# A change to a kernel

A Trainium2 kernel in raw Bass. Each change is traced through the code before it is run; then its result is given, and at the end why.

## The inputs

From the reference program:

~~~python
D_MODEL = 2048
BATCH = 1
SEQ = 256
DEPTH = 2
DEC_BATCH = 8
DEC_SEQ = 1
PAST_LEN = 256
PAGE_SIZE = 128
HS = 64
D_A = D_MODEL // 2
H_A = D_A // HS
R_W = 64
R_A = 64
R_V = 32
GN_EPS = 64e-5
HD = 64
D_B = D_MODEL // 2
H_B = D_B // HD
G_KV = 4
R_Q = H_B // G_KV
KV_W = G_KV * HD
CMP_LEN = 32
CMP_STRIDE = 16
CMP_HID = 128
SEL_LEN = 64
N_TOP = 16
WIN = 512
Q_BLOCK = 32
NUM_BUCKETS = 32
MAX_DIST = 128
SCALE = HD ** -0.5
A_COLS = 4 * D_A + R_W + R_A
B_COLS = 2 * D_B + 6 * KV_W + 3 * H_B
IN_COLS = A_COLS + B_COLS + 2 * D_MODEL
ALPHA = (2 * DEPTH) ** 0.25
BETA = (8 * DEPTH) ** -0.25
LN_EPS = 1e-5
NEG = -1e30
kernel_name = 'hybrid_rwkv7_nsa_decoder_step'
~~~

The reference program's inputs, by name, type and shape:

~~~text
x_prompt: float32 [1, 256, 2048]
x_sample: float32 [8, 1, 2048]
cache_kv: float32 [2, 20, 128, 4, 4, 64]
cache_win_kv: float32 [2, 8, 256, 2, 4, 64]
state_wkv: float32 [2, 8, 16, 64, 64]
state_shift: float32 [2, 8, 4224]
page_table: int32 [8, 2]
w_in: float32 [2, 2048, 11952]
mu_shift: float32 [2, 4224]
rw_w0: float32 [2, 1024]
rw_w2: float32 [2, 64, 1024]
rw_a0: float32 [2, 1024]
rw_a2: float32 [2, 64, 1024]
rw_kk: float32 [2, 1024]
rw_ka: float32 [2, 1024]
rw_rk: float32 [2, 16, 64]
rw_gn_g: float32 [2, 1024]
rw_gn_b: float32 [2, 1024]
rw_v0: float32 [1, 1024]
rw_v1: float32 [1, 1024, 32]
rw_v2: float32 [1, 32, 1024]
cmp_w1: float32 [2, 2, 2048, 128]
cmp_b1: float32 [2, 2, 128]
cmp_w2: float32 [2, 2, 128, 64]
cmp_b2: float32 [2, 2, 64]
rel_bias: float32 [32, 16]
w_up_a: float32 [2, 1024, 2048]
w_up_b: float32 [2, 1024, 2048]
w_out: float32 [2, 2048, 2048]
ln_g: float32 [2, 2048]
ln_b: float32 [2, 2048]
~~~

## The kernel

This version passes the check below. Parts that the changes do not touch are left out, as marked.

~~~python
import math
from contextlib import ExitStack
import numpy as np
import concourse.bass as bass
from concourse import mybir
F32 = mybir.dt.float32
I32 = mybir.dt.int32
ALU = mybir.AluOpType
ACT = mybir.ActivationFunctionType
AX = mybir.AxisListType
P = 128
D = 2048
KT = D // P
SEQ, NB = 256, 8
T = SEQ + NB
DEPTH = 2
HD = 64
NG, NH = 4, 16
R0, K0, V0, LO, Z0 = 0, 8, 16, 24, 25
Q0, KV0, GL, ZB0 = 33, 41, 53, 54
A_TILES = 33
H_TILES = 62
C = 64
NCH = SEQ // C
NPAIR = 8
LEVELS = 5
NBLK = 15
NSQ = NB + 1
KEYS = SEQ + 1
A_COLS = 4224
GL_COL = 6784
TAIL_COL = GL_COL + 48
NEG = -1e30
ALPHA = (2 * DEPTH) ** 0.25
LN_EPS, GN_EPS = 1e-5, 64e-5
DECAY = -math.exp(-0.5)
SCALE = HD ** -0.5
MU, PW0, PA0, PKK, PKA, PRK, PGG, PGB, PV0 = 0, 33, 41, 49, 57, 65, 73, 81, 89
LNG, LNB, CB1, B2K = 97, 113, 129, 131
N_PAR = 132
OM, W0H, A0H, V0H, KA1 = 0, 33, 41, 49, 57
N_DER = 65
IDENT, ONES, BLOCK, STRICT, INCL, LV0 = 0, 1, 2, 3, 4, 5
N_MATS = 11
SEL_W = 98 + P
SELT_C = N_MATS * P + SEQ + 2 + SEL_W
MASK_C = SELT_C + 2 * P
N_CONST = MASK_C + NB * NB
TILES = ([("lo", LO)] + [("v", V0 + i) for i in range(8)] + [("k", K0 + i) for i in range(8)] + [("r", R0 + i) for i in range(8)]
         + [("z", Z0 + i) for i in range(8)] + [("kv", KV0 + i) for i in range(12)] + [("gl", GL)] + [("q", Q0 + i) for i in range(8)]
         + [("zb", ZB0 + i) for i in range(8)] + [("ga", i) for i in range(16)] + [("gb", i) for i in range(16)]
         + [("up", i) for i in range(16)] + [("out", i) for i in range(16)])
N_TILES = len(TILES)
FIRST = {}
for number, (kind, _) in enumerate(TILES):
    FIRST.setdefault(kind, number)
BEHIND = {"low": 12, "bon": 6, "a1": 4, "tok": 10, "x2": 3}
BEHIND.update({f"y{j}": 2 for j in range(1, LEVELS + 1)})
BEHIND.update({f"z{j}": 4 for j in range(1, LEVELS + 1)})
for chunk in range(NCH):
    BEHIND.update({f"r{chunk}": 2, f"u{chunk}": 2, f"s{chunk}": 3})
def plan():
    upto = {}
    for L in range(DEPTH):
        first = L * N_TILES * KT
        m = upto[L, "start"] = first + (FIRST["r"] + 1) * KT
        m = upto[L, "ss"] = m + 10
        m = upto[L, "bc"] = m + 10
        for hp in range(NPAIR):
            m = upto[L, hp, "need"] = max(m, first + (FIRST["r"] + hp + 1) * KT)
            for name, n in BEHIND.items():
# ... lines 72 to 75 left out
        upto[L, "out"] = first + N_TILES * KT
    return upto
UPTO = plan()
def bucket(d):
    if d < 16:
        return max(d, 0)
    return min(31, 16 + int(math.log(d / 16) / math.log(8) * 16 + 1e-9))
def constants():
    p = np.arange(P)
    same = (p[:, None] // C) == (p[None, :] // C)
    strict = same & (p[:, None] < p[None, :])
    incl = same & (p[:, None] <= p[None, :])
    lv = []
    for m in (1, 2, 4, 8, 16, 32):
        lv.append((p[:, None] // (2 * m) == p[None, :] // (2 * m)) & (p[:, None] % (2 * m) < m) & (p[None, :] % (2 * m) >= m))
    mats = [np.eye(P), np.full((P, P), 1.0), same, strict, incl] + lv
    scan = np.tile((np.arange(SEQ) % C != 0)[None], (P, 1))
    rows = np.stack([p >= 31, p >= 0], 1)
    sel = np.arange(SEL_W)[None, :] == 98 + p[:, None] // HD
    selt = np.concatenate([(p[:, None] % 32) == 2 * v + p[None, :] // HD for v in range(2)], 1)
    mask = np.tile(np.eye(NB).reshape(1, NB * NB), (P, 1))
    parts = mats + [scan, rows, sel, selt, mask]
    return np.concatenate([np.asarray(m, np.float32) for m in parts], 1)
class Steps:
    def __init__(self, sem, rounds):
        self.sem, self.value, self.passed, self.names = sem, {}, [0], []
        for it, names in enumerate(rounds):
            for name in names.split():
                self.names.append((it, name))
                self.value[it, name] = len(self.names)
            self.passed.append(len(self.names))
        self.k = 0
    def done(self, ins, it, name):
        assert self.names[self.k] == (it, name), ((it, name), self.names[self.k])
        self.k += 1
        ins.then_inc(self.sem, 1)
def hybrid_trunk(nc, ins, outs):
# ... lines 113 to 115 left out
    with ExitStack() as ctx:
        def sb(name, shape, dt=F32):
            return ctx.enter_context(nc.sbuf_tensor(name, shape, dt))
        def sem(name):
            return ctx.enter_context(nc.semaphore(name))
        XT = sb("XT", [P, KT, T])
        H = sb("H", [P, H_TILES, T])
        WT = sb("WT", [P, 2, KT, P])
        CM = sb("CM", [P, N_CONST])
        PICK = sb("PICK", [48, 48])
        TOEP = sb("TOEP", [P, NH, 2 * P])
        BS = sb("BS", [NH, KEYS + NBLK])
        PT = sb("PT", [P, DEPTH, N_PAR])
        PD = sb("PD", [P, DEPTH, N_DER])
        SHT = sb("SHT", [P, DEPTH, A_TILES, NB])
        SHO = sb("SHO", [P, A_TILES, NB + 1])
        VF = sb("VF", [P, 8, T])
        VT = sb("VT", [P, 3, 4 * P])
        GT = sb("GT", [P, 2, 48])
        GS = sb("GS", [NH, 3, NB])
        KCT = sb("KCT", [P, 2, NSQ * NBLK])
        KNVC = sb("KNVC", [P, NSQ * 4 * HD])
        KN = KNVC[:, 0:8 * T].rearrange("p (t n) -> p t n", n=T)
        VC = KNVC[0:NBLK, :].rearrange("p (s n) -> p s n", n=4 * HD)
# ... lines 140 to 143 left out
        PAGES = sb("PAGES", [1, 2 * NB], I32)
        ARENA_N = 11860
        ARENA = sb("ARENA", [P, ARENA_N])
        used = [0]
        def fresh():
            used[0] = 0
        def take(rows, *shape):
            n = int(np.prod(shape))
            a = ARENA[0:rows, used[0]:used[0] + n]
            used[0] += n
            assert used[0] <= ARENA_N, used
            if len(shape) == 2:
                a = a.rearrange("p (a b) -> p a b", b=shape[1])
            if len(shape) == 3:
                a = a.rearrange("p (a b c) -> p a b c", b=shape[1], c=shape[2])
            return a
        PB = ctx.enter_context(nc.psum_tensor("PB", [P, 8, 512], F32))
        def cm(i, n=1):
            return CM[:, i * P:(i + n) * P]
        SCAN = CM[:, N_MATS * P:N_MATS * P + SEQ]
        ROWOK = CM[:, N_MATS * P + SEQ:N_MATS * P + SEQ + 1]
        ident = cm(IDENT)
        def to_row(k):
            at = SELT_C - SEL_W + 98 - (32 * (k % 4) + 2 * (k // 4))
            return CM[:, at:at + P]
        def from_row(k):
            j, v = k % 4, k // 4
            return slice(32 * j, 32 * j + 32), CM[32 * j:32 * j + 32, SELT_C + v * P:SELT_C + v * P + P]
        MASK = CM[0:NH, MASK_C:MASK_C + NB * NB].rearrange("p (b n) -> p b n", n=NB)
        fresh()
        TLO, VV1, SQ = take(P, T), take(32, T), take(P, 8, T)
        RN = take(P, T)
        used[0] -= 9 * T
        TH, XX = ARENA[:, used[0]:used[0] + 3 * T].rearrange("p (a b) -> p a b", b=T), take(P, 8, P)
        LW, AV, CS = take(P, T), take(P, 2, T), take(P, SEQ)
        GP, GI = take(P, NCH, C + 1), take(P, SEQ)
        TMP, BB, KP, RK, VS = (take(P, T) for _ in range(5))
        KF = RK
        AR = take(P, NCH, 2, C)
        BT, KTT, BC, KC = (take(P, SEQ) for _ in range(4))
        LT, RB, AK, RKK, YY = (take(P, 4, P) for _ in range(5))
        LM = take(P, 4, P)
        TOK = take(P, 3, 2, P)
        RS, US = take(P, 2, C), take(P, 2, C)
        ST = take(P, 2, P)
        SV = take(P, 6, C)
        fresh()
        S4, M4 = take(P, C, C), take(P, C, C)
        VEC, SA, YS, YS2 = take(P, 6, C), take(P, C), take(P, C), take(C, P)
        fresh()
        SQG, TZ, GNR = take(P, 8, T), take(P, 8, T), take(P, T)
        fresh()
        CTX = take(P, NSQ, NG, P)
        W1D, W2 = take(P, 16, P), take(P, HD)
        HX, HY, HT = take(P, 2, 270), take(P, 2, 270), take(P, 2, 270)
        SG = take(48, T)
        fresh()
        QS, KD, KCD, VG, VCG = take(P, 2, T), take(P, 2, SEQ), take(P, 16), take(P, 4, HD), take(NBLK, HD)
        SS, SC, NM, RSM, RR, CG = take(P, 2, 3 * P), take(P, 2, 16), take(P, 2, 3), take(P, 2, 3), take(P, 2, 3), take(P, 2, 3)
        PTS, PCT = take(P, 2, 3 * P), take(NBLK, SEQ)
        SVB, SVW = take(P, 4, 256), take(P, 4, 256)
        KTS, QALL, QBD = take(P, 4, 2, KEYS), take(P, 32, NB), take(P, 2, NH)
        SAS, SCS, VCB, KCB = take(NH, 2, KEYS), take(NH, 16), take(NBLK, 256), take(P, 2, NBLK)
        NMS, RSS, RRS, CGS = take(NH, 3), take(NH, 3), take(NH, 3), take(NH, 3)
        SNEW = take(NH, 2, NB)
        PTT, PNT, PCC, OALL = take(P, 64), take(NB, 32), take(NBLK, NH), take(P, 32, NB)
        fresh()
        LSQ, LST = take(P, KT, T), take(P, T)
# ... lines 212 to 222 left out
        S = {}
        def steps(phase, rounds, **engines):
            for e, names in engines.items():
                S[phase + "_" + e] = Steps(sem(phase + "_" + e), [names(i) if callable(names) else names for i in range(rounds)])
        lv = range(1, LEVELS + 1)
        ch = range(NCH)
        steps("par", 1, v="om half ka")
        steps("low", DEPTH, v="kk sq max rs kn kn2", a=lambda L: "lo" + (" vv" if L else "") + " sqrt", t=lambda L: ("vv " if L else "") + "ss bc bc2")
        steps("rw", DEPTH * NPAIR,
              t="low bon a1 tok x2 " + " ".join(f"y{j} z{j}" for j in lv) + " " + " ".join(f"r{c} u{c} o{c} s{c}" for c in ch),
              a="th exp sv tok x2 " + " ".join(f"y{j}" for j in lv) + " " + " ".join(f"r{c} u{c} o{c}" for c in ch),
              v=lambda it: ("lw one gate cum " + ("vd vg vm " if it >= NPAIR else "") + "kb kf kp rk at rt bt kt bc kc bon lt rb ak rkk x0 x1 lm1 "
                            + " ".join(f"lm{j + 1} z{j}" for j in range(1, LEVELS)) + f" z{LEVELS} st " + " ".join(f"s{c}" for c in ch)))
        steps("mix", DEPTH, a="tanh v gates pick", t="v0 v1 v2 v3 gates pick", v="gate")
        steps("mixv", DEPTH, a="v0 v1 v2")
        steps("rs", DEPTH, t="vec y", v="vec m1 sa w m2 s1 m3 s2 m4 y y2 out")
        steps("gn", DEPTH, t="mu mu2 var bc bc2", v="yc yc2 eps rs yn yn2 aff bon sz out", a="sq sq2 sqrt tanh")
        steps("cm", DEPTH * 2, a="ctx th", t="h out", v="x x2 x3 x4 g out")
        steps("ap", DEPTH * 2, a=" ".join(f"stg{e} " + " ".join(f"exp{e}{j} pt{e}{j}" for j in range(4)) for e in range(2)),
              t=" ".join(f"sc{e}{j} pt{e}{j} o{e}{j}" for e in range(2) for j in range(4)),
# ... lines 243 to 250 left out
        def on(eng, key, it, name):
            eng.wait_ge(S[key].sem, S[key].value[it, name])
        def before(eng, key, it):
            if S[key].passed[it]:
                eng.wait_ge(S[key].sem, S[key].passed[it])
        def mark(key, it, ins, name):
            S[key].done(ins, it, name)
        def projected(eng, L, kind, i=0):
            n = L * N_TILES + FIRST[kind] + i
            eng.wait_ge(tile_out[n % 2], n // 2 + 1)
        def all_projected(eng, L, kind, i):
            n = L * N_TILES + FIRST[kind] + i
            eng.wait_ge(tile_out[n % 2], n // 2 + 1)
            eng.wait_ge(tile_out[1 - n % 2], (n - 1) // 2 + 1)
        def a_tile(L, kind, t):
            return VF[:, t - V0, :] if kind == "v" and L == 0 else H[:, t, :]
        block = ctx.enter_context(nc.Block())
        @block.sync
        def _(sp):
            for q in range(4):
                sp.dma_start(XT[:, 4 * q:4 * q + 4, :], x_t[:, 4 * q:4 * q + 4, :]).then_inc(d_x[q], 16)
            for n in range(DEPTH * N_TILES):
                L, i = divmod(n, N_TILES)
                s, u = n % 2, n // 2
                if u:
                    sp.wait_ge(tile_done[s], u)
                for half in range(2):
                    sp.dma_start(WT[:, s, 8 * half:8 * half + 8, :], w_all[L, i, :, 8 * half:8 * half + 8, :]).then_inc(w_in_slot[s][half], 16)
        @block.gpsimd
        def _(po):
            def dma(out, in_, s):
                po.dma_start(out, in_).then_inc(s, 16)
# ... lines 283 to 294 left out
            for L in range(DEPTH):
# ... lines 296 to 309 left out
                on(po, "rw_a", (L + 1) * NPAIR - 1, f"o{NCH - 1}")
                po.wait_ge(st_wkv, (L + 1) * NPAIR * 32)
                dma(S4[:, :, :], states[L], d_state)
                on(po, "rs_v", L, "s2")
# ... lines 314 to 341 left out
            po.wait_ge(st_win, DEPTH * 16)
            po.wait_ge(st_wkv, DEPTH * NPAIR * 32)
            po.wait_ge(st_swkv, DEPTH * 16)
        @block.tensor
        def _(pe):
            mm, tr = nc.tensor.matmul, nc.tensor.transpose
            at = [0]
            def transpose(out, in_):
                return tr(out, in_, ident[0:in_.shape[0], 0:in_.shape[0]])
            def project(*place):
                while at[0] < UPTO[place]:
                    n, k = divmod(at[0], KT)
                    L, i = divmod(n, N_TILES)
                    kind, t = TILES[i]
                    s, u = n % 2, n // 2
                    if k == 0:
                        pe.wait_ge(w_in_slot[s][0], 16 * (u + 1))
                        if u:
                            pe.wait_ge(tile_out[s], u)
                        if kind == "lo" and L:
                            on(pe, "ln_v", L - 1, "aff")
                        if kind == "out" and t < 2:
                            all_projected(pe, L, "up", 15)
                    if n == 0 and k % 4 == 0:
                        pe.wait_ge(d_x[k // 4], 16)
                    if k == 8:
                        pe.wait_ge(w_in_slot[s][1], 16 * (u + 1))
                    m, bank, start, stop = P, 6 + s, k == 0, k == KT - 1
                    if kind == "up":
                        x = H[:, (Z0 if k < 8 else ZB0 - 8) + k, :]
                        bank, start, stop = (6 if k < 8 else 4) + s, k % 8 == 0, k % 8 == 7
                    elif kind == "out":
                        x = H[:, k, :]
                    else:
                        x = XT[:, k, :]
                        m = 48 if kind == "gl" else P
                    ins = mm(PB[0:m, bank, 0:T], WT[:, s, k, 0:m], x, start=start, stop=stop)
                    if k == KT - 1:
                        ins.then_inc(tile_done[s], 1)
                    at[0] += 1
            for L in range(DEPTH):
                project(L, "start")
                if L == 0:
                    pe.wait_ge(d_const, 80)
                if L:
                    all_projected(pe, L, "v", 7)
                    before(pe, "ln_v", L)
# ... lines 389 to 397 left out
                for k in range(6):
                    rows, sel = from_row(k)
                    ins = mm(PB[:, k, 0:T], sel, RN[rows, :], start=True, stop=True)
                mark("low_t", L, ins, "bc")
                project(L, "bc")
                on(pe, "low_v", L, "kn")
                for k in range(6, 8):
# ... lines 405 to 407 left out
                for hp in range(NPAIR):
                    it = L * NPAIR + hp
                    def wait(*pairs):
                        for key, name in pairs:
                            on(pe, key, it, name)
# ... lines 413 to 417 left out
                    else:
                        on(pe, "rw_a", it - 1, f"o{NCH - 1}")
                        on(pe, "rw_v", it - 1, f"s{NCH - 1}")
                    cols = slice(hp * P, hp * P + P)
                    mm(PB[:, 0, 0:T], WA2[0:C, cols], TLO[0:C, :], start=True, stop=True)
                    ins = mm(PB[:, 1, 0:T], WA2[C:P, cols], TLO[C:P, :], start=True, stop=True)
                    if L:
                        ins = mm(PB[:, 2, 0:T], V2W[:, cols], VV1[:, :], start=True, stop=True)
                    mark("rw_t", it, ins, "low")
                    project(L, hp, "low")
                    wait(("rw_v", "rk"), ("rw_a", "th"))
                    mark("rw_t", it, mm(PB[:, 0, 0:T], cm(BLOCK), RK[:, :], start=True, stop=True), "bon")
                    project(L, hp, "bon")
                    wait(("rw_v", "kt"),)
                    for src, bank in ((BT, 2), (KTT, 4)):
                        for q in range(4):
                            a, p = q // 2, q % 2
                            ra = slice(a * C, a * C + C)
                            ins = mm(PB[:, bank + a, p * 256:p * 256 + 256], src[ra, p * P:p * P + P],
                                     AR[ra, 2 * p:2 * p + 2].rearrange("p c a n -> p (c a n)"), start=True, stop=True)
                    mark("rw_t", it, ins, "a1")
                    project(L, hp, "a1")
                    wait(("rw_v", "bon"),)
                    vs = VS if L else VF[:, hp, :]
                    for i, src in enumerate((vs, BC, KC)):
                        for p in range(2):
                            ins = transpose(PB[:, 1 - i // 2, (i % 2) * 256 + p * P:(i % 2) * 256 + p * P + P], src[:, p * P:p * P + P])
                    mark("rw_t", it, ins, "tok")
                    project(L, hp, "tok")
                    wait(("rw_v", "x1"),)
                    for q in range(4):
                        ins = transpose(PB[:, 2, q * P:q * P + P], XX[:, 2 * q + 1, :])
                    mark("rw_t", it, ins, "x2")
                    project(L, hp, "x2")
                    for j in lv:
                        wait(("rw_v", f"lm{j}" if j == 1 else f"z{j - 1}"))
                        if j == 1:
                            wait(("rw_a", "x2"))
                        for q in range(4):
                            ins = mm(PB[:, 3, q * P:q * P + P], LM[:, q, :], XX[:, 2 * q, :], start=True, stop=True)
                        mark("rw_t", it, ins, f"y{j}")
                        project(L, hp, f"y{j}")
                        wait(("rw_a", f"y{j}"),)
                        for q in range(4):
                            if j < LEVELS:
                                mm(PB[:, 4 + q // 2, (q % 2) * 256:(q % 2) * 256 + P], XX[:, 2 * q + 1, :], YY[:, q, :],
                                   start=True, stop=True)
                            ins = mm(PB[:, 4 + q // 2, (q % 2) * 256 + P:(q % 2) * 256 + 2 * P], YY[:, q, :], XX[:, 2 * q + 1, :],
                                     start=True, stop=True)
                        mark("rw_t", it, ins, f"z{j}")
                        project(L, hp, f"z{j}")
                    wait(("rw_a", "tok"), ("rw_v", "st"))
                    for c in ch:
                        p, b = c // 2, C * (c % 2)
                        rb = slice(b, b + C)
                        if c:
                            wait(("rw_v", f"s{c - 1}"))
                        mm(PB[rb, 0, 0:P], AR[:, c, 0, :], ST[:, c % 2, :], start=True, stop=True)
                        for a in range(2):
                            q = 2 * a + p
                            ins = mm(PB[rb, 0, a * C:a * C + C], AK[rb, q, b:b + C], TOK[rb, 0, p, a * C:a * C + C],
                                     start=False, stop=True, skip_group_check=True)
                        mark("rw_t", it, ins, f"r{c}")
                        project(L, hp, f"r{c}")
                        wait(("rw_a", f"r{c}"))
                        for a in range(2):
                            ins = mm(PB[rb, 1, a * C:a * C + C], XX[rb, 2 * (2 * a + p) + 1, b:b + C], RS[rb, a, :],
                                     start=True, stop=True)
                        mark("rw_t", it, ins, f"u{c}")
                        project(L, hp, f"u{c}")
                        wait(("rw_a", f"u{c}"))
                        mm(PB[:, 2, 0:C], ST[:, c % 2, :], AR[:, c, 1, :], start=True, stop=True)
                        for a in range(2):
                            ra, q = slice(a * C, a * C + C), 2 * a + p
                            mm(PB[ra, 2, 0:C], US[rb, a, :], RB[rb, q, b:b + C], start=False, stop=False, skip_group_check=True)
                            ins = mm(PB[ra, 2, 0:C], TOK[rb, 0, p, a * C:a * C + C], RKK[rb, q, b:b + C], start=False, stop=True,
                                     skip_group_check=True)
                        mark("rw_t", it, ins, f"o{c}")
                        for a in range(2):
                            ra = slice(a * C, a * C + C)
                            mm(PB[ra, 3, 0:C], TOK[rb, 1, p, a * C:a * C + C], US[rb, a, :], start=True, stop=False)
                            ins = mm(PB[ra, 3, 0:C], TOK[rb, 2, p, a * C:a * C + C], TOK[rb, 0, p, a * C:a * C + C],
                                     start=False, stop=True)
                        mark("rw_t", it, ins, f"s{c}")
                        project(L, hp, f"s{c}")
                project(L, "mixers")
                on(pe, "rw_a", (L + 1) * NPAIR - 1, f"o{NCH - 1}")
                on(pe, "rw_v", (L + 1) * NPAIR - 1, f"s{NCH - 1}")
                for n, t in enumerate((6, 7, 10, 11)):
                    projected(pe, L, "kv", t)
                    if n:
# ... lines 509 to 512 left out
                    mark("mix_t", L, ins, f"v{n}")
                on(pe, "mix_v", L, "gate")
                for t in range(2):
                    ins = transpose(PB[:, 4, t * 48:t * 48 + 48], SG[:, t * P:t * P + P])
# ... lines 517 to 657 left out
        def _(sc):
            act = nc.scalar.activation
            at = [0]
            def copy(out, in_):
                return act(out, in_, ACT.Copy)
            def take_out(*place):
                while (at[0] + 1) * KT <= UPTO[place]:
                    n = at[0]
                    L, i = divmod(n, N_TILES)
                    kind, t = TILES[i]
                    s, u = n % 2, n // 2
                    at[0] += 1
                    if kind in ("up", "out"):
                        continue
                    sc.wait_ge(tile_done[s], u + 1)
                    psum = PB[:, 6 + s, 0:T]
                    if kind in ("lo", "v", "k", "r", "z"):
                        if kind == "lo" and L == 0:
                            on(sc, "par_v", 0, "om")
                        act(a_tile(L, kind, t), psum, ACT.Copy, scale=PD[:, L, OM + t:OM + t + 1]).then_inc(scaled, 1)
                    elif kind in ("kv", "q", "zb"):
                        copy(H[:, t, :], psum).then_inc(tile_out[s], 1)
                    elif kind == "gl":
                        copy(H[0:48, t, :], PB[0:48, 6 + s, 0:T]).then_inc(tile_out[s], 1)
                    else:
                        if kind == "gb" and t == 0:
                            sc.wait_ge(st_kv, 16 * (L + 1))
                        act(H[:, t if kind == "ga" else Q0 + t, :], psum, ACT.Tanh, scale=0.5).then_inc(tile_out[s], 1)
            for L in range(DEPTH):
# ... lines 687 to 699 left out
                for hp in range(NPAIR):
                    it = L * NPAIR + hp
                    def wait(*pairs):
                        for key, name in pairs:
                            on(sc, key, it, name)
# ... lines 705 to 710 left out
                    for i, col in enumerate((W0H, A0H, V0H)[:2 + L]):
                        ins = act(TH[:, i, :], PB[:, i, 0:T], ACT.Tanh, bias=PD[:, L, col + hp:col + hp + 1], scale=0.5)
                    mark("rw_a", it, ins, "th")
                    wait(("rw_v", "cum"), ("rw_v", "one"))
                    act(GP[:, :, 1:C + 1], CS.rearrange("p (c n) -> p c n", n=C), ACT.Exp)
                    act(GI[:, :], CS[:, :], ACT.Exp, scale=-1.0)
                    ins = act(SV[:, 1, hp * 8:hp * 8 + 8], LW[:, SEQ:T], ACT.Exp)
                    mark("rw_a", it, ins, "exp")
                    wait(("rw_v", "kp"))
                    vs = VS if L else VF[:, hp, :]
                    copy(SV[:, 0, hp * 8:hp * 8 + 8], H[:, hp, SEQ:T])
                    copy(SV[:, 2, hp * 8:hp * 8 + 8], KP[:, SEQ:T])
                    copy(SV[:, 3, hp * 8:hp * 8 + 8], vs[:, SEQ:T])
                    copy(SV[:, 4, hp * 8:hp * 8 + 8], KN[:, hp, SEQ:T])
                    mark("rw_a", it, copy(SV[:, 5, hp * 8:hp * 8 + 8], BB[:, SEQ:T]), "sv")
                    take_out(L, hp, "low")
                    take_out(L, hp, "bon")
                    take_out(L, hp, "a1")
                    wait(("rw_t", "tok"))
                    copy(TOK[:, 0:2].rearrange("p a b n -> p (a b n)"), PB[:, 1, :])
                    mark("rw_a", it, copy(TOK[:, 2].rearrange("p b n -> p (b n)"), PB[:, 0, 0:SEQ]), "tok")
                    take_out(L, hp, "tok")
                    wait(("rw_t", "x2"))
                    mark("rw_a", it, copy(XX[:, 0:8:2, :], PB[:, 2, :].rearrange("p (q n) -> p q n", n=P)), "x2")
                    take_out(L, hp, "x2")
                    for j in lv:
                        wait(("rw_t", f"y{j}"))
                        mark("rw_a", it, copy(YY.rearrange("p q n -> p (q n)"), PB[:, 3, :]), f"y{j}")
                        take_out(L, hp, f"y{j}")
                        take_out(L, hp, f"z{j}")
                    for c in ch:
                        rb = slice(C * (c % 2), C * (c % 2) + C)
                        wait(("rw_t", f"r{c}"))
                        mark("rw_a", it, copy(RS[rb].rearrange("p a n -> p (a n)"), PB[rb, 0, 0:P]), f"r{c}")
                        take_out(L, hp, f"r{c}")
                        wait(("rw_t", f"u{c}"))
                        mark("rw_a", it, copy(US[rb].rearrange("p a n -> p (a n)"), PB[rb, 1, 0:P]), f"u{c}")
                        take_out(L, hp, f"u{c}")
                        wait(("rw_t", f"o{c}"))
                        mark("rw_a", it, copy(H[:, hp, c * C:c * C + C], PB[:, 2, 0:C]), f"o{c}")
                        take_out(L, hp, f"s{c}")
                take_out(L, "mixers")
                projected(sc, L, "gl")
                before(sc, "rw_t", (L + 1) * NPAIR)
                before(sc, "rw_v", (L + 1) * NPAIR)
                mark("mix_a", L, act(SG[:, :], H[0:48, GL, :], ACT.Tanh, scale=0.5), "tanh")
                if L:
# ... lines 758 to 842 left out
        def _(ve):
            tt, ts, stt = nc.vector.tensor_tensor, nc.vector.tensor_scalar, nc.vector.scalar_tensor_tensor
            cp, red, recip = nc.vector.tensor_copy, nc.vector.tensor_reduce, nc.vector.reciprocal
            at, mixed = [0], [0]
            def spread(a, *shape):
                return a.broadcast_to(list(shape))
            def mix(*place):
                while (at[0] + 1) * KT <= UPTO[place]:
                    n = at[0]
                    L, i = divmod(n, N_TILES)
                    kind, t = TILES[i]
                    s, u = n % 2, n // 2
                    at[0] += 1
                    if kind not in ("lo", "v", "k", "r", "z"):
                        continue
                    mixed[0] += 1
                    mu = PT[:, L, MU + t:MU + t + 1]
                    dest = a_tile(L, kind, t)
                    ve.wait_ge(scaled, mixed[0])
                    cp(SHO[:, t, :], PB[:, 6 + s, SEQ - 1:T])
                    stt(dest[:, 1:SEQ], PB[:, 6 + s, 0:SEQ - 1], mu, dest[:, 1:SEQ], ALU.mult, ALU.add)
                    stt(dest[:, SEQ:T], SHT[:, L, t, :], mu, dest[:, SEQ:T], ALU.mult, ALU.add).then_inc(tile_out[s], 1)
# ... lines 865 to 869 left out
            for L in range(DEPTH):
                def own(key, name):
                    on(ve, key, L, name)
# ... lines 873 to 892 left out
                for hp in range(NPAIR):
                    it = L * NPAIR + hp
                    def wait(*names):
                        for n in names:
                            key, name = n if isinstance(n, tuple) else ("rw_v", n)
                            on(ve, key, it, name)
                    def v(name, ins):
                        mark("rw_v", it, ins, name)
                    def par(col):
                        return PT[:, L, col + hp:col + hp + 1]
                    q4 = lambda a: a.rearrange("p (c n) -> p c n", n=C)
# ... lines 904 to 906 left out
                    projected(ve, L, "r", hp)
                    wait(("rw_a", "th"))
                    if hp:
                        on(ve, "rw_t", it - 1, f"s{NCH - 1}")
# ... lines 911 to 914 left out
                    v("gate", ts(AV[:, 0:1 + L, :], TH[:, 1:2 + L, :], 0.5, 0.5, ALU.mult, ALU.add))
                    wait("lw")
                    v("cum", nc.vector.tensor_tensor_scan(CS[:, :], SCAN, LW[:, 0:SEQ], 0.0, ALU.mult, ALU.add))
                    wait("gate")
                    if L:
                        v("vd", tt(TMP[:, :], VF[:, hp, :], H[:, hp + V0, :], ALU.subtract))
                        wait("vd")
                        v("vg", tt(TMP[:, :], TMP[:, :], AV[:, 1, :], ALU.mult))
                        wait("vg")
                        v("vm", tt(VS[:, :], H[:, hp + V0, :], TMP[:, :], ALU.add))
                    v("kb", tt(BB[:, :], KN[:, hp, :], AV[:, 0, :], ALU.mult))
                    v("kf", ts(KF[:, :], AV[:, 0, :], par(PKA), PD[:, L, KA1 + hp:KA1 + hp + 1], ALU.mult, ALU.add))
                    wait("kf")
                    v("kp", tt(KP[:, :], kk, KF[:, :], ALU.mult))
                    wait("kp")
                    v("rk", stt(RK[:, :], rr, par(PRK), KP[:, :], ALU.mult, ALU.mult))
                    wait(("rw_a", "exp"))
                    v("at", stt(AR[:, :, 0, :], q4(KN[:, hp, 0:SEQ]), -1.0, GP[:, :, 0:C], ALU.mult, ALU.mult))
                    v("rt", tt(AR[:, :, 1, :], q4(H[:, hp, 0:SEQ]), GP[:, :, 1:C + 1], ALU.mult))
                    v("bt", tt(BT[:, :], BB[:, 0:SEQ], GI[:, :], ALU.mult))
                    v("kt", tt(KTT[:, :], KP[:, 0:SEQ], GI[:, :], ALU.mult))
                    wait("kt")
                    last_decay = spread(GP[:, :, C:C + 1], P, NCH, C)
                    v("bc", tt(q4(BC), q4(BT), last_decay, ALU.mult))
                    v("kc", tt(q4(KC), q4(KTT), last_decay, ALU.mult))
                    wait(("rw_t", "bon"))
                    v("bon", tt(H[:, hp + K0, :], PB[:, 0, 0:T], vs, ALU.mult))
                    mix(L, hp, "low")
                    mix(L, hp, "bon")
                    m4 = lambda m: cm(m).rearrange("p (c n) -> p c n", n=C).unsqueeze(1)
                    o4 = lambda a: a.rearrange("p q (c n) -> p q c n", n=C)
                    wait(("rw_t", "a1"))
                    def masked(out, bank, x, m):
                        for q in range(2):
                            src = PB[:, bank + q, :].rearrange("p (a c x n) -> p x a c n", a=2, x=2, n=C)[:, x]
                            ins = tt(o4(out[:, 2 * q:2 * q + 2]), src, spread(m4(m), P, 2, 2, C), ALU.mult)
                        return ins
                    v("lt", masked(LT, 2, 0, STRICT))
                    v("rb", masked(RB, 2, 1, INCL))
                    v("ak", masked(AK, 4, 0, STRICT))
                    v("rkk", masked(RKK, 4, 1, INCL))
                    wait("lt")
                    xt = XX[:, 1:8:2, :]
                    v("x0", tt(xt, LT[:, :, :], spread(cm(LV0).unsqueeze(1), P, 4, P), ALU.mult))
                    wait("x0")
                    v("x1", tt(xt, xt, spread(ident.unsqueeze(1), P, 4, P), ALU.add))
                    v("lm1", tt(LM[:, :, :], LT[:, :, :], spread(cm(LV0 + 1).unsqueeze(1), P, 4, P), ALU.mult))
                    mix(L, hp, "a1")
                    mix(L, hp, "tok")
                    mix(L, hp, "x2")
                    for j in range(1, LEVELS + 1):
                        wait(("rw_t", f"y{j}"))
                        if j < LEVELS:
                            v(f"lm{j + 1}", tt(LM[:, :, :], LT[:, :, :], spread(cm(LV0 + j + 1).unsqueeze(1), P, 4, P), ALU.mult))
                        mix(L, hp, f"y{j}")
                        wait(("rw_t", f"z{j}"))
                        if j > 1:
                            wait(f"z{j - 1}")
                        else:
                            wait(("rw_a", "x2"))
                        z = PB[:, 4:6, :].rearrange("p h (q n) -> p (h q) n", n=P)
                        if j < LEVELS:
                            v(f"z{j}", tt(XX[:, :, :], XX[:, :, :], z, ALU.add))
                        else:
                            v(f"z{j}", tt(xt, xt, z[:, 1:8:2, :], ALU.add))
                        mix(L, hp, f"z{j}")
                    if it:
                        ve.wait_ge(st_wkv, it * 32)
                    v("st", nc.vector.memset(ST[:, :, :], 0.0))
                    for c in ch:
# ... lines 985 to 987 left out
                        for a in range(2):
                            ra = slice(a * C, a * C + C)
                            ins = stt(ST[ra, (c + 1) % 2, ra], ST[ra, c % 2, ra], GP[ra, c, C:C + 1], PB[ra, 3, 0:C],
                                      ALU.mult, ALU.add)
                        v(f"s{c}", ins)
                        mix(L, hp, f"s{c}")
                mix(L, "mixers")
                own("mix_a", "tanh")
                mark("mix_v", L, ts(SG[:, :], SG[:, :], 0.5, 0.5, ALU.mult, ALU.add), "gate")
                own("rs_t", "vec")
                for a in range(2):
# ... lines 999 to 1053 left out
                for kd in range(2):
                    ik = L * 2 + kd
                    def wait2(*pairs):
                        for key, name in pairs:
                            on(ve, key, ik, name)
# ... lines 1059 to 1061 left out
                    mark("cm_v", ik, tt(HY[:, :, :], HX[:, :, :], HX[:, :, :], ALU.mult), "x2")
                    wait2(("cm_v", "x2"))
                    mark("cm_v", ik, ts(HY[:, :, :], HY[:, :, :], 0.044715, 1.0, ALU.mult, ALU.add), "x3")
                    wait2(("cm_v", "x3"))
# ... lines 1066 to 1080 left out
                    def wait3(*pairs):
                        for key, name in pairs:
                            on(ve, key, it, name)
# ... lines 1084 to 1134 left out
                    def wait4(*pairs):
                        for key, name in pairs:
                            on(ve, key, it, name)
# ... lines 1138 to 1294 left out
OUTPUTS = [(P, KT, T), (DEPTH, P, 12, T), (DEPTH, NB, P, 4, 256), (DEPTH, NPAIR, P, C), (DEPTH, P, A_TILES, NB + 1),
           (DEPTH, P, C, C)]
def kernel(**inputs):
# ... lines 1298 to 1301 left out
    arrays, ins, outs = {}, [], []
    for name, a in packed({k: _np.asarray(v) for k, v in inputs.items()}).items():
        arrays[f"in_{name}"] = a
        ins.append(nc.dram_tensor(f"in_{name}", a.shape, mybir.dt.from_np(a.dtype), kind="ExternalInput").ap())
    for i, shape in enumerate(OUTPUTS):
        outs.append(nc.dram_tensor(f"out_{i}", shape, F32, kind="ExternalOutput").ap())
# ... lines 1308 to 1311 left out
~~~

## The check

Each version is built for the chip and then run in the instruction-level simulator with its race detector on. The run must end, and the outputs must be finite and agree with the reference within bounds. A version can fail by a data race, a semaphore race, a deadlock, NaN or inf, wrong values, a read of memory that it has not written, or a refusal by the build. The simulator fills memory that was never written with NaN and refuses most reads of bytes that still belong to an earlier tile. The race detector takes semaphore waits and drains, with what follows from them, as order. Queue order serves between TensorE's matmuls and transposes, except in the row-tile case below; on another engine it does not order a compute instruction's write after an earlier compute instruction's read, whatever the distance. It also counts as data races, when nothing orders them, two engines on one PSUM bank and 32-partition quadrant, reads included; two matmuls from different row tiles of one tiling mode into one bank and quadrant; and two Pool instructions in which different Q7 cores both read or both write the same 16 partitions, the cores being counted from each operand's start partition. A wait on an engine's compute instruction covers its earlier compute instructions. Most reads of SBUF or PSUM bytes last written under another tensor's name are refused, padding included.

## Change 1, to the kernel above

~~~diff
--- before.py
+++ after.py
@@ -40,10 +40,14 @@
 N_PAR = 132
 OM, W0H, A0H, V0H, KA1 = 0, 33, 41, 49, 57
 N_DER = 65
-IDENT, ONES, BLOCK, STRICT, INCL, LV0 = 0, 1, 2, 3, 4, 5
-N_MATS = 11
+IDENT, ONES, BLOCK = 0, 1, 2
+N_MATS = 3
+SMALL_C = N_MATS * P
+STRICT, INCL, LV0, EYE = 0, 1, 2, 8
+N_SMALL = 9
+SCAN_C = SMALL_C + N_SMALL * C
 SEL_W = 98 + P
-SELT_C = N_MATS * P + SEQ + 2 + SEL_W
+SELT_C = SCAN_C + SEQ + 2 + SEL_W
 MASK_C = SELT_C + 2 * P
 N_CONST = MASK_C + NB * NB
 TILES = ([("lo", LO)] + [("v", V0 + i) for i in range(8)] + [("k", K0 + i) for i in range(8)] + [("r", R0 + i) for i in range(8)]
@@ -83,12 +87,11 @@
 def constants():
     p = np.arange(P)
     same = (p[:, None] // C) == (p[None, :] // C)
-    strict = same & (p[:, None] < p[None, :])
-    incl = same & (p[:, None] <= p[None, :])
+    s, t = p[:, None] % C, np.arange(C)[None, :]
     lv = []
     for m in (1, 2, 4, 8, 16, 32):
-        lv.append((p[:, None] // (2 * m) == p[None, :] // (2 * m)) & (p[:, None] % (2 * m) < m) & (p[None, :] % (2 * m) >= m))
-    mats = [np.eye(P), np.full((P, P), 1.0), same, strict, incl] + lv
+        lv.append((s // (2 * m) == t // (2 * m)) & (s % (2 * m) < m) & (t % (2 * m) >= m))
+    mats = [np.eye(P), np.full((P, P), 1.0), same, s < t, s <= t] + lv + [s == t]
     scan = np.tile((np.arange(SEQ) % C != 0)[None], (P, 1))
     rows = np.stack([p >= 31, p >= 0], 1)
     sel = np.arange(SEL_W)[None, :] == 98 + p[:, None] // HD
@@ -160,8 +163,10 @@
         PB = ctx.enter_context(nc.psum_tensor("PB", [P, 8, 512], F32))
         def cm(i, n=1):
             return CM[:, i * P:(i + n) * P]
-        SCAN = CM[:, N_MATS * P:N_MATS * P + SEQ]
-        ROWOK = CM[:, N_MATS * P + SEQ:N_MATS * P + SEQ + 1]
+        def small(i, n=1):
+            return CM[:, SMALL_C + i * C:SMALL_C + (i + n) * C]
+        SCAN = CM[:, SCAN_C:SCAN_C + SEQ]
+        ROWOK = CM[:, SCAN_C + SEQ:SCAN_C + SEQ + 1]
         ident = cm(IDENT)
         def to_row(k):
             at = SELT_C - SEL_W + 98 - (32 * (k % 4) + 2 * (k // 4))
@@ -174,15 +179,15 @@
         TLO, VV1, SQ = take(P, T), take(32, T), take(P, 8, T)
         RN = take(P, T)
         used[0] -= 9 * T
-        TH, XX = ARENA[:, used[0]:used[0] + 3 * T].rearrange("p (a b) -> p a b", b=T), take(P, 8, P)
+        TH, XX = ARENA[:, used[0]:used[0] + 3 * T].rearrange("p (a b) -> p a b", b=T), take(P, 8, C)
         LW, AV, CS = take(P, T), take(P, 2, T), take(P, SEQ)
         GP, GI = take(P, NCH, C + 1), take(P, SEQ)
         TMP, BB, KP, RK, VS = (take(P, T) for _ in range(5))
         KF = RK
         AR = take(P, NCH, 2, C)
         BT, KTT, BC, KC = (take(P, SEQ) for _ in range(4))
-        LT, RB, AK, RKK, YY = (take(P, 4, P) for _ in range(5))
-        LM = take(P, 4, P)
+        G4 = take(P, 8, 2, C)
+        YY, LM = take(P, 4, C), take(P, 4, C)
         TOK = take(P, 3, 2, P)
         RS, US = take(P, 2, C), take(P, 2, C)
         ST = take(P, 2, P)
@@ -231,7 +236,7 @@
         steps("rw", DEPTH * NPAIR,
               t="low bon a1 tok x2 " + " ".join(f"y{j} z{j}" for j in lv) + " " + " ".join(f"r{c} u{c} o{c} s{c}" for c in ch),
               a="th exp sv tok x2 " + " ".join(f"y{j}" for j in lv) + " " + " ".join(f"r{c} u{c} o{c}" for c in ch),
-              v=lambda it: ("lw one gate cum " + ("vd vg vm " if it >= NPAIR else "") + "kb kf kp rk at rt bt kt bc kc bon lt rb ak rkk x0 x1 lm1 "
+              v=lambda it: ("lw one gate cum " + ("vd vg vm " if it >= NPAIR else "") + "kb kf kp rk at rt bt kt bc kc bon g4 x0 x1 lm1 "
                             + " ".join(f"lm{j + 1} z{j}" for j in range(1, LEVELS)) + f" z{LEVELS} st " + " ".join(f"s{c}" for c in ch)))
         steps("mix", DEPTH, a="tanh v gates pick", t="v0 v1 v2 v3 gates pick", v="gate")
         steps("mixv", DEPTH, a="v0 v1 v2")
@@ -379,6 +384,7 @@
                     if k == KT - 1:
                         ins.then_inc(tile_done[s], 1)
                     at[0] += 1
+            each = [(q, slice(b * C, b * C + C)) for q in range(4) for b in range(2)]
             for L in range(DEPTH):
                 project(L, "start")
                 if L == 0:
@@ -429,12 +435,13 @@
                     mark("rw_t", it, mm(PB[:, 0, 0:T], cm(BLOCK), RK[:, :], start=True, stop=True), "bon")
                     project(L, hp, "bon")
                     wait(("rw_v", "kt"),)
-                    for src, bank in ((BT, 2), (KTT, 4)):
-                        for q in range(4):
-                            a, p = q // 2, q % 2
-                            ra = slice(a * C, a * C + C)
-                            ins = mm(PB[:, bank + a, p * 256:p * 256 + 256], src[ra, p * P:p * P + P],
-                                     AR[ra, 2 * p:2 * p + 2].rearrange("p c a n -> p (c a n)"), start=True, stop=True)
+                    for i, src in enumerate((BT, KTT)):
+                        for c in (0, 1, 2, 3):
+                            for a in ((c % 2), 1 - c % 2):
+                                ra, rb = slice(a * C, a * C + C), slice(c % 2 * C, c % 2 * C + C)
+                                col = (2 * i + c // 2) * P
+                                ins = mm(PB[rb, 2 + a, col:col + P], src[ra, c * C:c * C + C],
+                                         AR[ra, c].rearrange("p a n -> p (a n)"), start=True, stop=True)
                     mark("rw_t", it, ins, "a1")
                     project(L, hp, "a1")
                     wait(("rw_v", "bon"),)
@@ -445,24 +452,24 @@
                     mark("rw_t", it, ins, "tok")
                     project(L, hp, "tok")
                     wait(("rw_v", "x1"),)
-                    for q in range(4):
-                        ins = transpose(PB[:, 2, q * P:q * P + P], XX[:, 2 * q + 1, :])
+                    for q, rb in each:
+                        ins = mm(PB[rb, 5, q * C:q * C + C], XX[rb, 2 * q + 1, :], small(EYE)[rb], start=True, stop=True)
                     mark("rw_t", it, ins, "x2")
                     project(L, hp, "x2")
                     for j in lv:
                         wait(("rw_v", f"lm{j}" if j == 1 else f"z{j - 1}"))
                         if j == 1:
                             wait(("rw_a", "x2"))
-                        for q in range(4):
-                            ins = mm(PB[:, 3, q * P:q * P + P], LM[:, q, :], XX[:, 2 * q, :], start=True, stop=True)
+                        for q, rb in each:
+                            ins = mm(PB[rb, 3, q * C:q * C + C], LM[rb, q, :], XX[rb, 2 * q, :], start=True, stop=True)
                         mark("rw_t", it, ins, f"y{j}")
                         project(L, hp, f"y{j}")
                         wait(("rw_a", f"y{j}"),)
-                        for q in range(4):
-                            if j < LEVELS:
-                                mm(PB[:, 4 + q // 2, (q % 2) * 256:(q % 2) * 256 + P], XX[:, 2 * q + 1, :], YY[:, q, :],
-                                   start=True, stop=True)
-                            ins = mm(PB[:, 4 + q // 2, (q % 2) * 256 + P:(q % 2) * 256 + 2 * P], YY[:, q, :], XX[:, 2 * q + 1, :],
+                        if j < LEVELS:
+                            for q, rb in each:
+                                mm(PB[rb, 4, 2 * q * C:2 * q * C + C], XX[rb, 2 * q + 1, :], YY[rb, q, :], start=True, stop=True)
+                        for q, rb in each:
+                            ins = mm(PB[rb, 4, (2 * q + 1) * C:(2 * q + 2) * C], YY[rb, q, :], XX[rb, 2 * q + 1, :],
                                      start=True, stop=True)
                         mark("rw_t", it, ins, f"z{j}")
                         project(L, hp, f"z{j}")
@@ -474,23 +481,22 @@
                             wait(("rw_v", f"s{c - 1}"))
                         mm(PB[rb, 0, 0:P], AR[:, c, 0, :], ST[:, c % 2, :], start=True, stop=True)
                         for a in range(2):
-                            q = 2 * a + p
-                            ins = mm(PB[rb, 0, a * C:a * C + C], AK[rb, q, b:b + C], TOK[rb, 0, p, a * C:a * C + C],
+                            ins = mm(PB[rb, 0, a * C:a * C + C], G4[rb, 4 * a + 2 + p, 0, :], TOK[rb, 0, p, a * C:a * C + C],
                                      start=False, stop=True, skip_group_check=True)
                         mark("rw_t", it, ins, f"r{c}")
                         project(L, hp, f"r{c}")
                         wait(("rw_a", f"r{c}"))
                         for a in range(2):
-                            ins = mm(PB[rb, 1, a * C:a * C + C], XX[rb, 2 * (2 * a + p) + 1, b:b + C], RS[rb, a, :],
+                            ins = mm(PB[rb, 1, a * C:a * C + C], XX[rb, 2 * (2 * a + p) + 1, :], RS[rb, a, :],
                                      start=True, stop=True)
                         mark("rw_t", it, ins, f"u{c}")
                         project(L, hp, f"u{c}")
                         wait(("rw_a", f"u{c}"))
                         mm(PB[:, 2, 0:C], ST[:, c % 2, :], AR[:, c, 1, :], start=True, stop=True)
                         for a in range(2):
-                            ra, q = slice(a * C, a * C + C), 2 * a + p
-                            mm(PB[ra, 2, 0:C], US[rb, a, :], RB[rb, q, b:b + C], start=False, stop=False, skip_group_check=True)
-                            ins = mm(PB[ra, 2, 0:C], TOK[rb, 0, p, a * C:a * C + C], RKK[rb, q, b:b + C], start=False, stop=True,
+                            ra = slice(a * C, a * C + C)
+                            mm(PB[ra, 2, 0:C], US[rb, a, :], G4[rb, 4 * a + p, 1, :], start=False, stop=False, skip_group_check=True)
+                            ins = mm(PB[ra, 2, 0:C], TOK[rb, 0, p, a * C:a * C + C], G4[rb, 4 * a + 2 + p, 1, :], start=False, stop=True,
                                      skip_group_check=True)
                         mark("rw_t", it, ins, f"o{c}")
                         for a in range(2):
@@ -731,11 +737,11 @@
                     mark("rw_a", it, copy(TOK[:, 2].rearrange("p b n -> p (b n)"), PB[:, 0, 0:SEQ]), "tok")
                     take_out(L, hp, "tok")
                     wait(("rw_t", "x2"))
-                    mark("rw_a", it, copy(XX[:, 0:8:2, :], PB[:, 2, :].rearrange("p (q n) -> p q n", n=P)), "x2")
+                    mark("rw_a", it, copy(XX[:, 0:8:2, :], PB[:, 5, 0:4 * C].rearrange("p (q n) -> p q n", n=C)), "x2")
                     take_out(L, hp, "x2")
                     for j in lv:
                         wait(("rw_t", f"y{j}"))
-                        mark("rw_a", it, copy(YY.rearrange("p q n -> p (q n)"), PB[:, 3, :]), f"y{j}")
+                        mark("rw_a", it, copy(YY.rearrange("p q n -> p (q n)"), PB[:, 3, 0:4 * C]), f"y{j}")
                         take_out(L, hp, f"y{j}")
                         take_out(L, hp, f"z{j}")
                     for c in ch:
@@ -941,38 +947,33 @@
                     v("bon", tt(H[:, hp + K0, :], PB[:, 0, 0:T], vs, ALU.mult))
                     mix(L, hp, "low")
                     mix(L, hp, "bon")
-                    m4 = lambda m: cm(m).rearrange("p (c n) -> p c n", n=C).unsqueeze(1)
-                    o4 = lambda a: a.rearrange("p q (c n) -> p q c n", n=C)
+                    over = lambda m: spread(small(m).unsqueeze(1), P, 4, C)
                     wait(("rw_t", "a1"))
-                    def masked(out, bank, x, m):
-                        for q in range(2):
-                            src = PB[:, bank + q, :].rearrange("p (a c x n) -> p x a c n", a=2, x=2, n=C)[:, x]
-                            ins = tt(o4(out[:, 2 * q:2 * q + 2]), src, spread(m4(m), P, 2, 2, C), ALU.mult)
-                        return ins
-                    v("lt", masked(LT, 2, 0, STRICT))
-                    v("rb", masked(RB, 2, 1, INCL))
-                    v("ak", masked(AK, 4, 0, STRICT))
-                    v("rkk", masked(RKK, 4, 1, INCL))
-                    wait("lt")
+                    v("g4", tt(G4.rearrange("p q x n -> p q (x n)"), PB[:, 2:4, :].rearrange("p a (q n) -> p (a q) n", n=P),
+                               spread(small(STRICT, 2).unsqueeze(1), P, 8, P), ALU.mult))
+                    wait("g4")
                     xt = XX[:, 1:8:2, :]
-                    v("x0", tt(xt, LT[:, :, :], spread(cm(LV0).unsqueeze(1), P, 4, P), ALU.mult))
+                    lt = G4.rearrange("p (a s) x n -> p a s x n", a=2)[:, :, 0:2, 0, :]
+                    four = lambda a: a.rearrange("p (a s) n -> p a s n", a=2)
+                    level = lambda m: spread(small(m).unsqueeze(1).unsqueeze(1), P, 2, 2, C)
+                    v("x0", tt(four(xt), lt, level(LV0), ALU.mult))
                     wait("x0")
-                    v("x1", tt(xt, xt, spread(ident.unsqueeze(1), P, 4, P), ALU.add))
-                    v("lm1", tt(LM[:, :, :], LT[:, :, :], spread(cm(LV0 + 1).unsqueeze(1), P, 4, P), ALU.mult))
+                    v("x1", tt(xt, xt, over(EYE), ALU.add))
+                    v("lm1", tt(four(LM), lt, level(LV0 + 1), ALU.mult))
                     mix(L, hp, "a1")
                     mix(L, hp, "tok")
                     mix(L, hp, "x2")
                     for j in range(1, LEVELS + 1):
                         wait(("rw_t", f"y{j}"))
                         if j < LEVELS:
-                            v(f"lm{j + 1}", tt(LM[:, :, :], LT[:, :, :], spread(cm(LV0 + j + 1).unsqueeze(1), P, 4, P), ALU.mult))
+                            v(f"lm{j + 1}", tt(four(LM), lt, level(LV0 + j + 1), ALU.mult))
                         mix(L, hp, f"y{j}")
                         wait(("rw_t", f"z{j}"))
                         if j > 1:
                             wait(f"z{j - 1}")
                         else:
                             wait(("rw_a", "x2"))
-                        z = PB[:, 4:6, :].rearrange("p h (q n) -> p (h q) n", n=P)
+                        z = PB[:, 4, :].rearrange("p (q n) -> p q n", n=C)
                         if j < LEVELS:
                             v(f"z{j}", tt(XX[:, :, :], XX[:, :, :], z, ALU.add))
                         else:
~~~

### Trace

1. Hunks, in order.
- Constants: `N_MATS` goes 11 to 3. Nine C-wide masks follow at `SMALL_C`. `SCAN`, `ROWOK` and `SELT_C` move.
- `constants()`: masks become [P, 64]; `s == t` is added as `EYE`.
- Arena: `XX` shrinks from `take(P, 8, P)` to `take(P, 8, C)`; `LT, RB, AK, RKK` become `G4`; `YY, LM` halve; everything after `XX` moves down.
- Steps: `lt rb ak rkk` become `g4`.
- Tensor: a1 writes banks 2 and 3; x2 is a matmul into bank 5; y uses bank 3, z bank 4; r/u/o read `G4` and the narrow `XX`.
- Scalar: x2 is copied from bank 5, y from bank 3, columns 0:256.
- Vector: one masked multiply, then x0/x1/lm/z on 64-wide blocks.

2. Do the constants line up? The list is eye, ones, same (384 columns), then strict, incl, six levels, eye (9 × 64 = 576). Indices are STRICT 0, INCL 1, LV0 2 to 7, EYE 8. The highest level used is `LV0 + j + 1` with j = 4, giving 7, which is m = 32. `SCAN_C` = 960 matches the concatenation. The offsets agree.

3. Does a1 form the same blocks? For i, c, a the output is `PB[rb, 2 + a, col:col + P]` with col = (2i + c//2)·128. c = 0, a = 0, i = 0: rows 0:64, bank 2, column 0. c = 3, a = 0, i = 1: rows 64:128, bank 2, column 384. In `G4` the block is 4a + 2i + p and x picks at or rt. The mask pair `small(STRICT, 2)` puts strict on x = 0 and incl on x = 1. Consumers: b-side r_t is `4 * a + p, 1`, k-side a_t is `4 * a + 2 + p, 0`, k-side r_t is `4 * a + 2 + p, 1`. All match the old RB, AK and RKK.

4. Could two row tiles meet in one bank and quadrant? In a1 the contraction rows are `ra` and the bank is 2 + a, so bank 2 only sees row tile 0 and bank 3 only row tile 64. In x2, y and z, rows and output partitions are both `rb`, so the row tiles hit different quadrants. The check counts matmuls from different row tiles as a race only in one tiling mode and in the same bank and quadrant. Between a1 and y1, the chain a1, g4, x0, x1 and lm1 is waited on. No conflict here.

5. Are banks free when written? Bank 3 was read by the previous `s3`, awaited at the pair's top. Bank 2 was read by `o3`, also awaited, and by `th` for L = 1, awaited before bon. Bank 5 in x2 comes after x1. Bank 3 at y1 waits `lm1`, after g4. Bank 4 at z2 waits `z1`. `s0` into bank 3 follows `y5`'s copy through the waits. These hold.

6. Is the x2 matmul a transpose? out[m, n] = Σ XX[k, m]·EYE[k, n] = XX[n, m], within each 64-row half. The operands start at 0 or 64 with K = M = 64, legal tile positions. Views: `lt` has shape P,2,2,64 taking blocks 4a + p, and `four(xt)` has the same shape. Fine.

7. Arena offsets now. `TLO` 0:264, `VV1` 264:528, `SQ` 528:2640, `RN` 2640:2904. `used[0] -= 9 * T` returns to 528. `TH` is a bare slice `ARENA[:, used[0]:used[0] + 3 * T]`, which does not advance `used`: 528:1320. `XX` is taken from the same 528.
- Before: `XX` 528:1552, wider than `TH`, so `LW` began at 1552, clear of `TH`.
- After: `XX` 528:1040, so `LW` is 1040:1304, `AV` 1304:1832, `CS` 1832:2088.
`TH` ends at 1320. Its planes are 0 at 528:792, 1 at 792:1056, 2 at 1056:1320. So `LW[:, 0:16]` is exactly `TH[:, 1, 248:264]`, the rest of `LW` lies in plane 2, and `AV[:, 0, 0:16]` is the end of plane 2.

8. Does this overlap bite in time? First pair, L = 0: Scalar writes planes 0 and 1 and marks `th`. Vector waits `("rw_a", "th")` and runs in the order `lw one gate cum`. The `lw` and `one` lines are left out, but step names fix the order, and `cum` reads `LW` after `wait("lw")`, so `lw` fills `LW`. Then
`v("gate", ts(AV[:, 0:1 + L, :], TH[:, 1:2 + L, :], 0.5, 0.5, ...))`
reads 792:1056, of which 1040:1056 were just written by `lw`. `wait("lw")` is printed only after `gate`. Thus a Vector write and a later Vector read of the same bytes appear unordered. The skill's VectorE page says the pipeline drain does not make a same-engine read-after-write safe without a semaphore.

9. Could an unseen wait lie among the left-out lines before `gate`? The printed `wait("lw")` directly after `gate` would be redundant then. Even with such a wait, `gate` would read decay values in place of tanh for tokens 248 to 263, including all eight decode tokens, so the values would be wrong. In L = 1 the damage is larger: plane 2, the v gate, is overwritten almost entirely, and `gate` itself writes `AV` columns over the tail of its own input.

10. Other moved buffers. New ends: `VS` 3924, `KC` 5460, `G4` 6484, `LM` 6996, `TOK` 7764, `US` 8020, `ST` 8276, `SV` 8660. `S4` 0:4096 is loaded after the last `o3` and state stores and misses `SV`; `M4` ends at 8192, below `SV`. `VEC` 8192:8576 overlaps `SV`, but the visible `own("rs_t", "vec")` precedes the Vector work that fills it. No earlier fault arises.

11. Ranking: the PSUM and index rewrite looks sound. The arena overlap comes first, in the first pair: an unordered write by `lw` and read by `gate` of 16 columns. With the race detector on, a data race is forecast ahead of the wrong values the same overlap would cause.

Verdict before the run: it fails with a data race (chance of passing: 4 in 100).

### Result

The version failed with a data race.

~~~text
RaceCondition: Single-core race (core 0)
READ(ARENA) without proper synchronization with prior op WRITE(ARENA) which is DVE instruction #68, but this READ is only synchronized with DVE instructions through #67.
Prior Instruction I-14921 : DVE TensorScalarPtr wait:S[low_v]>=6 out=[dt.float32@ARENA_set+1040:[[11860, 128], [1, 264]]] in=[dt.float32@ARENA_set+528:[[11860, 128], [1, 264]], -0.3032653298563167, -0.3032653298563167] op0=AluOpType.mult reverse0=False op1=AluOpType.add reverse1=False apply_transpose=False is_tensor_scalar_addr=False is_scalar_tensor_tensor=False is_tensor_tensor_scan=False negate_second_output=False  update:S[rw_v]++1
Current Instruction I-14923 : DVE TensorScalarPtr out=[dt.float32@ARENA_set+1304:[[11860, 128], [1, 264]]] in=[dt.float32@ARENA_set+792:[[11860, 128], [1, 264]], 0.5, 0.5] op0=AluOpType.mult reverse0=False op1=AluOpType.add reverse1=False apply_transpose=False is_tensor_scalar_addr=False is_scalar_tensor_tensor=False is_tensor_tensor_scan=False negate_second_output=False  update:S[rw_v]++1
~~~

## Trying a fix

Step 7 located this fault. `lw` writes `LW` at ARENA 1040:1304; `gate`, the current instruction, reads `TH` plane 1 from 792, 264 wide, so columns 1040:1056 meet. The slice `TH` needs all 3 * T columns reserved, as the narrow `XX` no longer covers them.

~~~diff
--- before.py
+++ after.py
@@ -180,5 +180,5 @@
         RN = take(P, T)
         used[0] -= 9 * T
-        TH, XX = ARENA[:, used[0]:used[0] + 3 * T].rearrange("p (a b) -> p a b", b=T), take(P, 8, C)
+        TH, XX = take(P, 3, T), take(P, 8, C)
         LW, AV, CS = take(P, T), take(P, 2, T), take(P, SEQ)
         GP, GI = take(P, NCH, C + 1), take(P, SEQ)
~~~

`TH` becomes 528:1320, `XX` 1320:1832 and `LW` starts at 1832, so `lw` and `gate` share nothing. Everything later moves up 792: `SV` is 9068:9452, below 11860. That also clears `SV` of `SG` (8340:8604) and `VEC` to `YS2` (8192:8832); reserving only 280 more columns would leave `SV` at 8556, still touching both. `SG` and `YS2` now meet `TOK`, `RS`, `US` and `ST`, whose last uses look awaited. Left-out waits are the remaining risk. Chance of passing: 83 in 100.

The patched version passed the check.

The pass confirms that the patch cures the fault: `TH`, `XX` and `LW` no longer share columns, and the program reads other bytes than before. No wait is added. It gives up the space that `XX` shared with `TH`, so later pair buffers move up 792 columns. The waits in left-out lines on which `SG` and `YS2` rest held in the simulator; the patched version was not run on a chip.

## Why change 1 failed

A raw slice of the arena reserves nothing; only what is taken next keeps later buffers off it. Before change 1, `XX` ended at 1552, past the end of `TH` at 1320, and that width alone protected `LW`. That a VectorE read after a VectorE write needs a wait or an explicit drain comes from the message and the check's rule, and the Trainium skill's VectorE page agrees that the pipeline drain alone does not make it safe.

On a chip `gate` would likely take decay values for tanh: `one` stands between `lw` and `gate`, and by the VectorE page one intervening op removes the stale read. A wait alone would make the wrong values certain. In layer 1, `lw` also covers 248 of the 264 columns of plane 2.

The trace in hindsight. The forecast was right. Step 7 decided it by recomputing the arena, and step 8 by placing `lw` before `gate` with the wait after it. Step 8 rested on step names for the left-out `lw` and `one` lines; the message now shows that write and its place. The wrong values of step 9 were not run. The patched version's pass supports the mask, bank and matmul rewrite of steps 2 to 6 in the simulator. It does not settle step 10's `VEC` over `SV`: the repair moves `SV` from 8276 to 9068, past `VEC`'s end at 8576. Nor does it settle `SG` at 8340:8604, which also lay over `SV` at 8276:8660 and which step 10 did not list.

To carry over. When a buffer shrinks in a bump-allocated arena, recompute the offsets of any raw slice that does not advance the counter, and check that every buffer written while the slice is still to be read lies clear of it. A buffer written only after the slice's last read, with that order waited on, may share its bytes, as `XX` did with `TH` before the change.
